# A change to a kernel

A Trainium2 kernel in raw Bass. Each change is traced through the code before it is run; then its result is given, and at the end why.

## The inputs

From the reference program:

~~~python
D_MODEL = 1024
BATCH = 1
SEQ = 256
DEPTH = 2
POOL_WINDOWS = (2, 4, 8, 16)
POOL_GROUPS = len(POOL_WINDOWS)
POOL_GROUP_DIM = D_MODEL // POOL_GROUPS
POOL_WIDTH = POOL_GROUPS * POOL_GROUP_DIM
ATTN_GROUPS = ((128, 1), (512, 4), (2048, 16))
HEADS_PER_GROUP = 4
N_HEADS = HEADS_PER_GROUP * len(ATTN_GROUPS)
HEAD_DIM = D_MODEL // 8
ATTN_WIDTH = N_HEADS * HEAD_DIM
ATTN_OUT = HEADS_PER_GROUP * HEAD_DIM
Q_BLOCK = 64
NEG_INF = -1e30
N_BUCKETS = 32
MAX_DISTANCE = 1024
D_FF = ((8 * D_MODEL // 3 + 255) // 256) * 256
CONV_WIDTH = 3
EPS = 1e-6
SPLITS = [int(s) for s in np.cumsum([POOL_WIDTH, ATTN_WIDTH, ATTN_WIDTH, ATTN_WIDTH, D_MODEL])]
IN_WIDTH = POOL_WIDTH + 3 * ATTN_WIDTH + 2 * D_MODEL
DEPTH_2 = 1
GRID_W = 64
CTX_LEN = 256
HEAD_DIM_2 = D_MODEL // 16
A_HEADS = 4
B_HEADS = 4
C_HEADS = 8
A_WIDTH = A_HEADS * HEAD_DIM_2
B_WIDTH = B_HEADS * HEAD_DIM_2
C_WIDTH = C_HEADS * HEAD_DIM_2
MIX_WIDTH = A_WIDTH + B_WIDTH + C_WIDTH
HGRN_CHUNK = 16
def setup_inputs(seed=0):
    out = dict(first_inputs(seed))
    for name, value in second_inputs(seed + 1).items():
        if name != "x":
            out[name + "_2"] = value
    return out
def setup_inputs(seed=0):
    import zlib
    import numpy as np
    out = dict(_drawn_inputs(seed))
    spreads = {}
    factors = {'pool_scale': 3.872,
     'norm1': 3.139,
     'conv_b': 17.528,
     'rel_bias': 2.947,
     'norm1_gain_2': 7.641,
     'norm2_gain_2': 36.6,
     'b_ada_2': 2.704,
     'hgrn_gn_gain_2': 64.0,
     'rwkv_w_up_2': 32.208,
     'rwkv_a0_2': 8.0,
     'rwkv_kk_scale_2': 64.0,
     'rwkv_k_a_2': 8.0,
     'rwkv_ln_gain_2': 64.0,
     'rwkv_ln_bias_2': 64.0,
     'na_q_gain_2': 64.0,
     'na_k_gain_2': 64.0,
     'na_rpb_2': 64.0,
     'b_router_group_2': 51.848,
     'b_router_expert_2': 64.0,
     'norm2': 5.626,
     'ctx_2': 3.043,
     'c_ctx_2': 4.304,
     'rwkv_w0_2': 8.0}
    for name, (base, spread) in spreads.items():
        noise = np.random.default_rng([zlib.crc32(name.encode()), seed]).standard_normal(out[name].shape)
        drawn = base * np.exp(spread * noise) if base else spread * noise
        out[name] = jnp.asarray(drawn.astype(out[name].dtype))
    for name, factor in factors.items():
        out[name] = (out[name] * factor).astype(out[name].dtype)
    return out
~~~

## The kernel

This version passes the check below. Parts that the changes do not touch are left out, as marked.

~~~python
from contextlib import ExitStack
import numpy as np
import concourse.bass as bass
from concourse import mybir
F32 = mybir.dt.float32
U32 = mybir.dt.uint32
ALU = mybir.AluOpType
ACT = mybir.ActivationFunctionType
AX_X = mybir.AxisListType.X
P = 128
D = 1024
KT = D // P
S = 256
ST = S // P
# ... lines 15 to 37 left out
    jobs = [("x1", j, "dve") for j in range(4)]
# ... lines 39 to 145 left out
N_EXP, PER_GROUP, MG, D_EXP = 32, 8, 4, 512
QUAD = 4
SLOTS_E = P // QUAD
TURNS = N_EXP // QUAD
TURN_BLOCKS = 3 * QUAD
# ... lines 151 to 232 left out
def second_plan():
    both = ("act", "dve")
    jobs = [("vec", 0, "dve")]
# ... lines 236 to 264 left out
            if 1 <= g < 17:
                jobs.append(("nt", g - 1, "act"))
            if g >= 2:
                jobs.append(("no", g - 2, "dve"))
        elif step == "group":
            jobs += group_jobs(*g)
    jobs += [("mt", j, "act") for j in range(3)]
    jobs += [("rc", 0, "dve")]
    jobs += [("st", i, "dve") for i in range(1, 7)]
    jobs += [("sa", j, "dve") for j in range(2)]
# ... lines 275 to 281 stand in the diff
assert len(JOB2) == len(JOBS2)
EMPTIED2 = {}
_count = {"act": 0, "dve": 0}
for _name, _j, _e in JOBS2:
    _count[_e] += 1
    EMPTIED2[(_name, _j)] = (_e, _count[_e])
def second_banks():
    order = [job[:2] for job in JOBS2 if job[0] != "wout"]
    for j, after in enumerate((("st", 3), ("st", 4), ("gg", 0), ("gg", 0))):
        order.insert(order.index(after) + 1 + (j == 3), ("wout", j))
# ... lines 292 to 304 left out
def second_constants():
# ... lines 306 to 326 left out
    pos = np.arange(S)
    inv = (np.float32(10000.0) ** (-np.arange(16, dtype=np.float32) / 16)).astype(np.float32)
    ang = np.concatenate([(pos // GRID_W).astype(np.float32)[:, None] * inv,
                          (pos % GRID_W).astype(np.float32)[:, None] * inv], axis=1)
# ... lines 331 to 344 left out
        pair = (s // (2 * b) == t // (2 * b)) & (s // b != t // b)
# ... lines 346 to 349 left out
    moe[:, P:2 * P] = 1.0
    moe[:, 2 * P:2 * P + S // SLOTS_E] = SLOTS_E * np.arange(S // SLOTS_E)
    moe[:, 2 * P + S // SLOTS_E:] = np.arange(SLOTS_E)
    return {"c2_base": base, "c2_attn": attn, "c2_levels": hg, "c2_moe": moe}
class Area:
    pass
class Chain:
    def __init__(self, eng, sem):
        self.eng, self.sem, self.base, self.n = eng, sem, 0, 0
    def __call__(self, ins):
# ... lines 360 to 366 stand in the diff
        def sb(name, shape, dt=F32):
            return ctx.enter_context(nc.sbuf_tensor(name, shape, dt))
        def sem(name):
            return ctx.enter_context(nc.semaphore(name))
        def rounded_views(*pieces):
            with ExitStack() as over:
                return [over.enter_context(nc.sbuf_tensor(name, shape, F32R if name[:3] != "gap" else F32))
                        for name, shape in pieces]
        F32R = mybir.dt.float32r
        [w_low] = rounded_views(("w_low", [P, SLOTS, BLOCK]))
# ... lines 377 to 380 left out
        ident = sb("ident", [P, P])
# ... lines 382 to 435 left out
        bank = [ctx.enter_context(nc.psum_tensor(f"bank{i}", [P, 512], F32)) for i in range(4)]
        ps_s = ctx.enter_context(nc.psum_tensor("ps_s", [P, 1024], F32))
        ps_t = ctx.enter_context(nc.psum_tensor("ps_t", [P, 1024], F32))
# ... lines 439 to 631 left out
        gsel, ge, gmx = part(ST, MG), part(ST, MG), part(ST)
        esel, eg, ee, emx = part(ST, MG, PER_GROUP), part(ST, PER_GROUP), part(ST, PER_GROUP), part(ST)
        sel1, sel2, m2, order = part(ST, PER_GROUP), part(ST, PER_GROUP), part(ST), part(PER_GROUP)
        sel = part(ST, N_EXP)
        over = part(S // SLOTS_E)
        most, sweeps_f = part(1), part(1)
        moe_c = part(2 * P + S // SLOTS_E)
        earlier, all_ones, sweep_from = moe_c[:, 0:P], moe_c[:, P:2 * P], moe_c[:, 2 * P:]
# ... lines 640 to 647 left out
        comb, posm = part(ST, N_EXP + QUAD), part(ST, N_EXP + QUAD)
        sweeps_i = part(1).bitcast(mybir.dt.int32)
        slot_no = part(SLOTS_E)
        pcol, ccol = part(ST, QUAD), part(ST, QUAD)
        pick, put = part(ST, P), part(ST, P)
# ... lines 653 to 657 left out
        banks8 = [b[:, :] for b in bank] + [ps_s[:, 0:512], ps_s[:, 512:1024], ps_t[:, 0:512], ps_t[:, 512:1024]]
        vec_in, early_in, base_in, late_in, mod_in = sem("vec_in"), sem("early_in"), sem("base_in"), sem("late_in"), sem("mod_in")
        rpb_in, rpb_out, nhank_in, moe_c_in, stored = sem("rpb_in"), sem("rpb_out"), sem("nhank_in"), sem("moe_c_in"), sem("stored")
        full2, moe_full, moe_used = sem("full2"), sem("moe_full"), sem("moe_used")
# ... lines 662 to 667 left out
        gexp_out, moe_sg, r3_ready = sem("gexp_out"), sem("moe_sg"), sem("r3_ready")
        xg_act, hidT_ready, rc_ready = sem("xg_act"), sem("hidT_ready"), sem("rc_ready")
        dve_emptied2 = sem("dve_emptied2")
        lb_ready, ms2, hn_ready = sem("lb_ready"), sem("ms2"), sem("hn_ready")
        ctx_ready, xs2_ready, mul_ready = sem("ctx_ready"), sem("xs2_ready"), sem("mul_ready")
        kc_ready, ksum_ready, xp_ready, lev_f = sem("kc_ready"), sem("ksum_ready"), sem("xp_ready"), sem("lev_f")
        hms_ready, mixa_ready = sem("hms_ready"), sem("mixa_ready")
        qk_turned, nneg_ready = sem("qk_turned"), sem("nneg_ready")
        reset_ready, kksq_ready, kn_ready, exp_in, group_ready = sem("reset_ready"), sem("kksq_ready"), sem("kn_ready"), sem("exp_in"), sem("group_ready")
        m0_done, mt_ready, state_ready = sem("m0_done"), sem("mt_ready"), sem("state_ready")
# ... lines 678 to 684 stand in the diff
        def wait_full2(eng, job):
            eng.wait_ge(full2, JOB2[job] + 1)
        def wait_emptied2(eng, job):
            who, n = EMPTIED2[job]
            eng.wait_ge(act_emptied2 if who == "act" else dve_emptied2, n)
        def wait_block2(eng, n):
            eng.wait_ge(loaded[SLOT2[n]], 16 * (NB1 // SLOTS + TURN2[n]))
        def expert_slot(m):
            return EXPERT_ORDER[m % SLOTS_X]
        def expert_block(m):
# ... lines 695 to 703 left out
        def turn(sw_, pair, odd, n, of):
            return sw_ * (TURNS * of) + pair * (2 * of) + (odd * of + n)
        def dispatched(sw_, pair, odd):
            return sw_ * TURNS + pair * 2 + (odd + 1)
# ... lines 708 to 718 left out
        def _(sp):
# ... lines 720 to 742 left out
            def flat(name, off, n, m):
                return bass.AP(tensor=d[name].tensor, offset=off, ap=[[m, n], [1, m]])
            def spread(name, off, n, parts=P):
                return bass.AP(tensor=d[name].tensor, offset=off, ap=[[0, parts], [1, n]])
            def mod_at(part_of, c, ap):
                at_ = (part_of // 2) * P * 512 + (part_of % 2) * 2 * SLOTS_E * 512 + c * 512
                return bass.AP(tensor=mod_dram.tensor, offset=at_, ap=ap)
            def bias_of_set(i):
                if i:
                    sp.wait_ge(mod_out, 16 * i)
                sp.dma_start(ada_sum, bass.AP(tensor=d["b_ada_2"].tensor, offset=ADA_COLS * i,
# ... lines 754 to 757 left out
            def early_load(j):
# ... lines 759 to 777 left out
                elif j == 4:
                    sp.dma_start(ctxb[:, :, :], d["ctx_2"][0].rearrange("(t p) n -> p t n", p=P)).then_inc(early_in, 16)
                    sp.dma_start(normf, spread("norm_f", 0, D)).then_inc(early_in, 16)
                    sp.dma_start(gain2, bass.AP(tensor=d["norm2_gain_2"].tensor, offset=0, ap=[[KT, P], [1, KT]]))\
# ... lines 782 to 789 left out
                elif j == 6:
                    sp.wait_ge(rpb_in, 16)
                    sp.dma_start(rpb_dram, rstage[:, :, :]).then_inc(rpb_out, 16)
                    for hd in range(2):
                        for dst, name in ((lng, "rwkv_ln_gain_2"), (lnb, "rwkv_ln_bias_2")):
                            sp.dma_start(dst[64 * hd:64 * hd + 64, :, :],
                                         bass.AP(tensor=d[name].tensor, offset=64 * hd, ap=[[0, 64], [P, 2], [1, 64]]))\
# ... lines 797 to 816 left out
            def gain_row(l, name):
                sp.dma_start(grow, bass.AP(tensor=d[name].tensor, offset=l * D, ap=[[0, P], [1, D]])).then_inc(gain_in, 16)
            for t in range(ST):
                sp.dma_start(h[:, t, :], d["x"][0, t * P:(t + 1) * P, :]).then_inc(h_in[t], 16)
            for n, (l, name, j) in enumerate(BLOCKS1):
# ... lines 822 to 837 left out
                if n == SLOTS - 1:
# ... lines 839 to 841 left out
                    sp.dma_start(inv[:, :, :], d["c_inv"].unsqueeze(0).broadcast_to([P, 4, S])).then_inc(inv_in, 16)
# ... lines 843 to 848 left out
                    for c, vec in enumerate(("c_2", "c_ctx_2")):
                        sp.dma_start(craw[:, c, :], bass.AP(tensor=d[vec].tensor, offset=0, ap=[[KT, P], [1, KT]]))\
# ... lines 851 to 854 left out
                if (l, name, j) == (0, "k", 1):
                    sp.wait_ge(tab_out, 16)
                    sp.dma_start(bias[:, :, :], bass.AP(tensor=tab_dram.tensor, offset=0,
# ... lines 858 to 874 left out
            for n in range(len(BLOCKS2)):
# ... lines 876 to 884 left out
                if n == 2:
                    sp.wait_ge(rpb_out, 16)
                    for q in range(2):
                        for r in range(6):
                            src = bass.AP(tensor=rpb_dram.tensor, offset=(1 - q + r) * P,
# ... lines 890 to 892 left out
            def load_pair(sw_, pair):
                for odd in range(2):
                    for b in range(TURN_BLOCKS):
                        m = odd * TURN_BLOCKS + b
                        which, c = b // QUAD, b % QUAD
                        s = expert_slot(m)
                        k = (2, 2, 1)[which]
                        src = gates_d[which][bass.ds(pair * (2 * QUAD) + odd * QUAD, QUAD)].rearrange("u (p k) n -> p u k n", p=P)
                        sp.wait_ge(moe_used, used_by(sw_, pair, m - SLOTS_X + 1))
                        sp.dma_start(expert_block(m).rearrange("p (u k n) -> p u k n", u=QUAD, k=k),
# ... lines 903 to 918 left out
        def _(pe):
# ... lines 920 to 922 left out
            def bias_table():
# ... lines 924 to 929 left out
                for l in range(DEPTH):
                    mm = pe.transpose(ps_s[:, 512 + l * VEC_ROWS:512 + (l + 1) * VEC_ROWS], rows[0:VEC_ROWS, l, :],
                                      ident[0:VEC_ROWS, 0:VEC_ROWS])
# ... lines 933 to 946 left out
            for l in range(DEPTH):
# ... lines 948 to 952 left out
                def x_job(name, j):
# ... lines 954 to 956 left out
                    for kk in range(4):
# ... lines 958 to 961 left out
                        else:
                            mm = pe.transpose(b[:, kk * P:(kk + 1) * P], xn[:, t, k * P:(k + 1) * P], ident[:, :])
                    mm.then_inc(bank_full, 1)
                def split_rows(name, j, xh, xl, tokens_out=False, low_ready=None, x_parts=None):
# ... lines 966 to 973 left out
                    for k in range(last + 1):
# ... lines 975 to 980 left out
                        for m, (ww, xx) in enumerate(((high, xh), (high, xl), (low, xh))):
                            for i in range(2):
                                part_of = slice(i * P, (i + 1) * P)
                                left, right = (xx[:, k, part_of], ww[:, k, :]) if tokens_out else \
                                    (ww[:, k, part_of], xx[:, k, :])
                                mm = pe.matmul(b[:, i * S:(i + 1) * S], left, right, start=k == 0 and m == 0 and i == 0,
                                               stop=k == last and m == 2, skip_group_check=True)
# ... lines 988 to 1007 left out
                def turn_probs(i):
# ... lines 1009 to 1011 left out
                    for k in range(NG * ST):
                        mm = pe.transpose(ps_t[:, k * P:(k + 1) * P], logit[:, i % 2, k * P:(k + 1) * P], ident[:, :])
# ... lines 1014 to 1081 left out
                for i in range(N_DOWN):
                    if l == DEPTH - 1 and i == 3:
                        wait_emptied(pe, l, ("up", FT - 1))
                        pe.wait_ge(vec_in, 16 * N_VEC2_DMA)
                        pe.transpose(bank2("vec", 0)[:, 0:N_VEC2], vrows[0:N_VEC2, :], ident[0:N_VEC2, 0:N_VEC2]).then_inc(full2, 1)
# ... lines 1087 to 1102 left out
            def fill(name, j):
                n = JOB2[(name, j)]
                assert n == done2[0], (name, j, JOBS2[done2[0]])
                done2[0] += 1
                return open_bank(name, j)
# ... lines 1108 to 1111 left out
            def mix_out(j, ks, last):
# ... lines 1113 to 1120 left out
                for k in ks:
                    mm = pe.matmul(b[:, :], mixT[:, k, t * P:(t + 1) * P], w2(B_WOUT + half)[:, k, :],
                                   start=not last and k == ks[0], stop=last and k == ks[-1], skip_group_check=True)
# ... lines 1124 to 1148 left out
            def turn4(name, j, src):
                b = fill(name, j)
                for kk_ in range(2):
                    for t in range(ST):
                        mm = pe.transpose(b[:, kk_ * S + t * P:kk_ * S + t * P + P], src(2 * j + kk_, t), ident[:, :])
                mm.then_inc(full2, 1)
            def heads64(b, chunks, lhs, rhs, start=True, stop=True, out=None, skip=False):
                for c in chunks:
                    for hd in range(2):
                        q = slice(64 * hd, 64 * hd + 64)
                        o = c if out is None else out(c)
                        mm = pe.matmul(b[q, 64 * o:64 * o + 64], lhs(q, c), rhs(q, c), start=start, stop=stop,
                                       skip_group_check=skip)
# ... lines 1162 to 1171 left out
            def level(name, j, par, parts):
                b = fill(name, j)
                q = slice(64 * par, 64 * par + 64)
# ... lines 1175 to 1178 left out
            idn = lambda q, c: ident[q, q]
# ... lines 1180 to 1182 left out
            def group_step(stage, g):
                dr, pr = g // 2, g % 2
                w = work[pr]
                if stage == "gates":
                    q = slice(64 * dr, 64 * dr + 64)
# ... lines 1188 to 1220 left out
                elif stage == "Psi":
                    wait_emptied2(pe, ("H", g))
                    b = fill("PS", g)
                    for c in every:
                        for hd in range(2):
                            q = slice(64 * hd, 64 * hd + 64)
# ... lines 1227 to 1244 left out
            def near(i):
                if i < 16:
                    hd, t = i // 2, i % 2
                    q = slice(64 * (hd % 2), 64 * (hd % 2) + 64)
# ... lines 1249 to 1251 left out
                if 1 <= i < 17:
                    b = fill("nt", i - 1)
                    pe.wait_ge(nprob_ready, i)
                    for k in range(4):
                        mm = pe.transpose(b[:, k * P:(k + 1) * P], nL[:, (i - 1) % 2, k * P:(k + 1) * P], ident[:, :])
# ... lines 1257 to 1265 left out
            for step, g in MIXER_STEPS:
                if step == "proj":
                    project(*g)
                elif step == "carry":
                    pe.wait_ge(kc_ready, 2)
                    for dr in range(2):
                        b = fill("kcT", dr)
                        for t in range(ST):
                            for pr in range(2):
                                mm = pe.transpose(b[:, t * A_W + pr * P:t * A_W + (pr + 1) * P],
                                                  Kd[:, dr, pr, t * P:(t + 1) * P], ident[:, :])
# ... lines 1277 to 1301 left out
                elif step == "hsum":
# ... lines 1303 to 1307 left out
                    for t in range(ST):
                        b = fill("ho", t)
                        for pr in range(2):
                            for dr in range(2):
                                pe.matmul(b[:, pr * P:(pr + 1) * P], Qd[:, dr, pr, t * P:(t + 1) * P], hst[:, dr, pr, :],
                                          start=dr == 0, stop=False, skip_group_check=True)
                            for hd in (2 * pr, 2 * pr + 1):
                                o = b[:, hd * 64:hd * 64 + 64]
                                pe.matmul(o, AT[:, hd % 2, t, pr, :], ai[:, t, hd * 64:hd * 64 + 64], start=False, stop=False,
                                          skip_group_check=True)
                                mm = pe.matmul(o, ATx[:, hd % 2, 1 - t, pr, :], ai[:, 1 - t, hd * 64:hd * 64 + 64],
                                               start=False, stop=True, skip_group_check=True)
# ... lines 1320 to 1380 left out
            for i in range(1, 7):
                b = fill("st", i)
                for g in range(4):
                    c = step_chunks(i)[g // 2]
                    for hd in range(2):
                        q = slice(64 * hd, 64 * hd + 64)
# ... lines 1387 to 1393 left out
            for dr in range(2):
                b = fill("sa", dr)
                for pr in range(2):
                    g = 2 * dr + pr
                    for c in lat:
                        i = 4 + (c if dr == 0 else 3 - c)
                        for hd in range(2):
                            q = slice(64 * hd, 64 * hd + 64)
# ... lines 1402 to 1406 left out
            for pr in range(2):
                for c in lat:
                    for hd in range(2):
                        q = slice(64 * hd, 64 * hd + 64)
# ... lines 1411 to 1420 left out
            for pr in range(2):
                for c in lat:
                    for hd in range(2):
                        q = slice(64 * hd, 64 * hd + 64)
# ... lines 1425 to 1429 left out
            for pr in range(2):
                for c in lat:
                    for hd in range(2):
                        q = slice(64 * hd, 64 * hd + 64)
# ... lines 1434 to 1443 left out
            def turn_h(j):
# ... lines 1445 to 1447 left out
                for kk in range(4):
                    k = 4 * half + kk
                    mm = pe.transpose(b[:, kk * P:(kk + 1) * P], h[:, t, k * P:(k + 1) * P], ident[:, :])
                mm.then_inc(full2, 1)
            def route(b, j):
                half, t = j // 2, j % 2
                wait_emptied2(pe, ("hx", j))
                for kk in range(4):
                    k = 4 * half + kk
                    mm = pe.matmul(b[:, t * 36:(t + 1) * 36], h2T[:, k, t * P:(t + 1) * P], wr[:, k, :],
                                   start=j == 0 and kk == 0, stop=half == 1 and kk == 3, skip_group_check=True)
                return mm
            mix_out(0, (2, 3), True)
            mix_out(1, (2, 3), True)
            turn_h(0)
            mix_out(2, (2, 3), True)
            turn_h(1)
            mix_out(3, (2, 3), True)
# ... lines 1466 to 1492 stand in the diff
                        for t in range(ST):
                            mm = pe.matmul(banks8[j][:, i * P:(i + 1) * P], xs[:, t, k * P:(k + 1) * P], pick[:, t, :],
# ... lines 1495 to 1507 stand in the diff
                        for u in range(QUAD):
                            q = slice(SLOTS_E * u, SLOTS_E * (u + 1))
                            mm = pe.matmul(banks8[2 + which][q, :], xg[:, k, q], ww[:, u, k % 2, :], start=k == 0,
                                           stop=k == KT - 1)
                    mm.then_inc(moe_used, 1)
                pe.wait_ge(moe_hid, turn(sw_, pair, odd, 1, 1))
                for k in range(D_EXP // P):
                    mm = pe.transpose(banks8[4][:, k * P:(k + 1) * P], hid[:, k::D_EXP // P], ident[:, :])
                mm.then_inc(moe_full, 1)
                pe.wait_ge(hidT_ready, turn(sw_, pair, odd, 1, 1))
                for k in range(D_EXP // P):
                    m = m0 + 2 * QUAD + k
                    pe.wait_ge(loaded[expert_slot(m)], expert_loads(sw_, pair, m))
                    ww = expert_block(m).rearrange("p (u n) -> p u n", u=QUAD)
                    for half in range(2):
                        for u in range(QUAD):
                            q = slice(SLOTS_E * u, SLOTS_E * (u + 1))
                            mm = pe.matmul(banks8[5 + half][q, :], hidT[:, k, q], ww[:, u, half * 512:(half + 1) * 512],
                                           start=k == 0, stop=k == D_EXP // P - 1)
                    mm.then_inc(moe_used, 1)
                for j in range(4):
                    half, t = j // 2, j % 2
                    if t == 0:
                        pe.wait_ge(yg_dve, turn(sw_, pair, odd, half + 1, 2))
                    pe.matmul(banks8[BACK[j]], putT[:, t, :], yg[:, half * 512:(half + 1) * 512], start=True, stop=True)\
                        .then_inc(moe_full, 1)
            pe.wait_ge(rt_done, 1)
            sweeps = pe.value_load(sweeps_i[0:1, 0:1], min_val=1, max_val=S // SLOTS_E)
            with pe.Fori(0, sweeps) as sw_:
                with pe.Fori(0, TURNS // 2) as pair:
                    for odd in range(2):
                        expert_turn(sw_, pair, odd)
        @block.scalar
        def _(act_eng):
            a = act_eng
            a.dma_start(grow[0:1, :], bass.AP(tensor=d["norm1"].tensor, offset=0, ap=[[0, 1], [1, D]])).then_inc(gain_in, 16)
            a.dma_start(ident[:, :], d["c_ident"]).then_inc(ident_in, 16)
# ... lines 1545 to 1555 left out
            def first_part(k):
                c = slice(4 * k, 4 * k + 4)
# ... lines 1558 to 1570 left out
            for l in range(DEPTH):
# ... lines 1572 to 1594 left out
                else:
                    for j in range(4):
                        t, half = j // 2, j % 2
                        c = slice(half * 512, (half + 1) * 512)
# ... lines 1599 to 1649 left out
                for j in range(4):
# ... lines 1651 to 1654 left out
                    for t in range(ST):
                        c = slice(j * HALF, (j + 1) * HALF)
# ... lines 1657 to 1698 left out
            for j in range(4):
                t, c = j // 2, slice((j % 2) * 512, (j % 2 + 1) * 512)
# ... lines 1701 to 1707 left out
            def full_bank(job):
                wait_full2(a, job)
                return bank2(*job)
            def x2_evac(name, dst, w, mul, add):
                for j in (0, 2):
                    b = full_bank((name, j))
# ... lines 1714 to 1718 left out
            def take(job, dst, func=ACT.Copy, scale=1.0, n=512, split=None):
                b = full_bank(job)[:, 0:n]
# ... lines 1721 to 1726 left out
            def project(name, j):
                if name == "aq":
                    take((name, j), aq[:, :, :], split=2)
                elif name in ("ff", "fb"):
                    f, kx = (fF, kF) if name == "ff" else (fB, kB)
                    b = full_bank((name, j))
# ... lines 1733 to 1740 left out
                elif name == "b":
                    b = full_bank((name, j))
# ... lines 1743 to 1757 left out
            def group_step(stage, g):
                dr, pr = g // 2, g % 2
                w = work[pr]
                if stage == "gates":
                    for name, dst, vec in (("wz", w.sw, "rwkv_w0_2"), ("az", w.aa, "rwkv_a0_2")):
                        c = VEC2[vec][0] + g
                        b = full_bank((name, g))
# ... lines 1765 to 1784 left out
                elif stage == "H":
                    b = full_bank(("H", g))
# ... lines 1787 to 1868 left out
            def expert_turn(sw_, pair, odd):
                m0 = odd * TURN_BLOCKS
                a.wait_ge(moe_full, turn(sw_, pair, odd, 1, 8))
# ... lines 1872 to 1875 left out
                a.wait_ge(moe_full, turn(sw_, pair, odd, 3, 8))
                a.activation(putT[:, :, :].rearrange("p t s -> p (t s)"), banks8[7][:, 0:ST * P], ACT.Copy)
                a.wait_ge(moe_used, used_by(sw_, pair, m0 + QUAD))
                a.activation(sg, banks8[2], ACT.Silu).then_inc(moe_sg, 1)
                a.wait_ge(moe_full, turn(sw_, pair, odd, 4, 8))
                a.activation(hidT[:, :, :].rearrange("p k s -> p (k s)"), banks8[4], ACT.Copy).then_inc(hidT_ready, 1)
# ... lines 1882 to 1888 left out
        def _(v):
# ... lines 1890 to 1905 left out
            def second_vectors():
                wait_full2(v, ("vec", 0))
                v.tensor_copy(cols2, bank2("vec", 0)[:, 0:N_VEC2]).then_inc(dve_emptied2, 1)
# ... lines 1909 to 2157 left out
            def full_bank(job):
                wait_full2(v, job)
                return bank2(*job)
            def x2_evac(name, dst, mul, add):
                for j in (1, 3):
# ... lines 2163 to 2166 left out
                    ins.then_inc(dve_emptied2, 1)
# ... lines 2168 to 2179 left out
            def shift(j):
                b = full_bank(("b", j))
# ... lines 2182 to 2193 left out
                ins.then_inc(dve_emptied2, 1)
            def level_f(n):
# ... lines 2196 to 2201 left out
                if n <= len(LEVELS):
# ... lines 2203 to 2205 left out
                    for r in range(2):
                        shape = [P, S // (2 * bw), bw]
                        chain(v.tensor_tensor(x[:, r, :, 0, :], x[:, r, :, 0, :],
                                              ip[:, r, :, 1, bw - 1:bw].broadcast_to(shape), ALU.mult))
                        chain(v.tensor_tensor(ip[:, r, :, 1, :], ip[:, r, :, 1, :],
                                              ip[:, r, :, 0, bw - 1:bw].broadcast_to(shape), ALU.mult))
            at3 = [AT[:, par, :, :, :].rearrange("p t r s -> p (t r) s") for par in range(2)]
            def near(i):
                if i < 16:
                    hd, t = i // 2, i % 2
                    o = 64 + 3 * (i % 4)
                    b = full_bank(("ns", i))
# ... lines 2218 to 2224 left out
                    v.tensor_scalar(L[:, S:T2], b[:, S:T2], H2 ** -0.5, None, ALU.mult).then_inc(dve_emptied2, 1)
                    wait_emptied2(v, ("ns", i))
                    chain(v.tensor_reduce(st[:, o + 2:o + 3], L, AX_X, ALU.max))
                    v.tensor_scalar(st[:, o:o + 1], st[:, o + 2:o + 3], -1.0, None, ALU.mult).then_inc(nneg_ready, 1)
                if i >= 2:
# ... lines 2230 to 2233 left out
                    b = full_bank(("no", i - 2))
                    v.tensor_scalar(mixtok[:, t, A_W + 64 * hd:A_W + 64 * hd + 64], b[:, 0:64], st[:, o + 2:o + 3], None,
                                    ALU.mult).then_inc(dve_emptied2, 1)
            def mask(m, dr, n=NCH):
                return rw_mask[:, 9 * dr + m:9 * dr + m + 1, :].broadcast_to([P, n, 64])
            def b3(job):
                return full_bank(job).rearrange("p (c t) -> p c t", t=64)
            idb = id64.unsqueeze(1).broadcast_to([P, NCH, 64])
            def group_step(stage, g):
                dr, pr = g // 2, g % 2
                w = work[pr]
                if stage == "gates":
# ... lines 2246 to 2255 left out
                    v.tensor_tensor(w.kapt[:, :, :], cc3, cc3[:, :, e:e + 1].broadcast_to([P, NCH, CH]), ALU.subtract)\
# ... lines 2257 to 2277 left out
                elif stage == "products":
                    v.tensor_tensor(w.LT[:, :, :], b3(("LT", g)), mask(0, dr), ALU.mult).then_inc(dve_emptied2, 1)
# ... lines 2280 to 2284 left out
                    v.tensor_tensor(w.X[:, :, :], idb, w.X[:, :, :], ALU.subtract).then_inc(dve_emptied2, 1)
                    wait_emptied2(v, ("L1", g))
                    v.tensor_tensor(w.MT[:, :, :], w.LT[:, :, :], mask(3, dr), ALU.mult).then_inc(mt_ready, 1)
                    v.tensor_tensor(w.M2T[:, :, :], b3(("M2T", g)), mask(0, dr), ALU.mult).then_inc(dve_emptied2, 1)
                    v.tensor_tensor(NN[:, g, :, :, :].rearrange("p a c t -> p (a c) t"), b3(("NN", g)), mask(1, dr), ALU.mult)\
                        .then_inc(dve_emptied2, 1)
                elif stage == "H":
                    chain(v.tensor_tensor(PhiT[:, g, :, :], idb, w.dend.unsqueeze(2).broadcast_to([P, NCH, 64]), ALU.mult))
                    v.tensor_tensor(PhiT[:, g, :, :], PhiT[:, g, :, :], b3(("PH", g)), ALU.subtract)\
                        .then_inc(dve_emptied2, 1)
# ... lines 2295 to 2299 left out
                elif stage[0] == "X":
                    n = int(stage[-1])
                    if n < 5:
                        v.tensor_tensor(w.X[:, :, :], w.X[:, :, :], b3(("XU", 8 * g + n)), ALU.subtract)\
                            .then_inc(dve_emptied2, 1)
                    v.tensor_tensor(w.XT[:, :, :], w.XT[:, :, :], b3(("XTU", 8 * g + n)), ALU.subtract)\
                        .then_inc(dve_emptied2, 1)
# ... lines 2307 to 2309 left out
            for step, g in MIXER_STEPS:
                if step == "proj" and g[0] == "b":
                    shift(g[1])
                elif step == "carry":
# ... lines 2314 to 2334 left out
                    for j in range(2):
                        b = full_bank(("hs", j))
                        v.tensor_tensor(hst[:, j, :, :], b[:, 0:A_W].rearrange("p (r m) -> p r m", r=2),
                                        ones_blk.unsqueeze(1).broadcast_to([P, 2, P]), ALU.mult).then_inc(dve_emptied2, 1)
                elif step == "diag":
                    for par in range(2):
                        b = full_bank(("diag", par))
                        v.tensor_copy(at3[par], b.rearrange("p (h s) -> p h s", h=4)).then_inc(dve_emptied2, 1)
                    wait_emptied2(v, ("diag", 1))
                elif step == "level":
                    level_f(g + 1)
                    for j in range(4):
# ... lines 2347 to 2349 left out
                        b = full_bank(("lev", 4 * g + j))
                        v.copy_predicated(at3[par], hg_mask[:, 2 * g + dr:2 * g + dr + 1, :].broadcast_to([P, 4, P]),
                                          b.rearrange("p (h s) -> p h s", h=4)).then_inc(dve_emptied2, 1)
                elif step == "cross":
                    level_f(len(LEVELS) + 1)
                elif step == "hout":
                    v.wait_ge(hsq_ready, 1)
                    chain(v.tensor_reduce(st[:, 32:40], hsq[:, :, :].rearrange("p t (h d) -> p (t h) d", d=64), AX_X, ALU.add))
# ... lines 2358 to 2361 left out
                    chain(v.tensor_tensor(hv, hv, st[:, 32:40].unsqueeze(2).broadcast_to([P, 8, 64]), ALU.mult))
                    chain(v.tensor_tensor(ho[:, :, :], ho[:, :, :], hgain.unsqueeze(1).broadcast_to([P, ST, A_W]), ALU.mult))
                    v.tensor_tensor(mixtok[:, :, 0:A_W], ho[:, :, :], ag[:, :, :], ALU.mult).then_inc(mixa_ready, 1)
                    v.wait_ge(mixa_ready, 1)
                elif step == "window":
                    b = full_bank(("nb", g))
                    v.tensor_tensor(nbias[:, g, :, :], b[:, 0:384].rearrange("p (r c) -> p r c", r=6),
                                    win.unsqueeze(1).broadcast_to([P, 6, 64]), ALU.add).then_inc(dve_emptied2, 1)
                elif step == "qsum":
                    for j, dst in enumerate((nst[0:8, 0, :], nst[0:8, 1:3, :].rearrange("p a s -> p (a s)"))):
                        b = full_bank(("qs", j))
                        v.tensor_scalar(dst, b[0:8, 0:S * (j + 1)], 1.0 / 64, EPS, ALU.mult, ALU.add).then_inc(dve_emptied2, 1)
# ... lines 2374 to 2380 left out
                elif step == "qnorm":
                    v.wait_ge(nroot_ready, 1)
                    v.reciprocal(nst[0:8, :, :], nst[0:8, :, :]).then_inc(nrec_ready, 1)
                    for j in range(6):
                        x = cq[:, 2 * j:2 * j + 2, :].rearrange("p a s -> p (a s)") if j < 2 else ck[:, j - 2, :]
                        v.scalar_tensor_tensor(x, x, col("na_q_gain_2" if j < 2 else "na_k_gain_2", 0), full_bank(("qn", j)),
                                               ALU.mult, ALU.mult).then_inc(dve_emptied2, 1)
                    wait_emptied2(v, ("qn", 5))
                elif step == "rope":
                    x = (cq, cq, ck, ck)[g][:, 2 * (g % 2):2 * (g % 2) + 2, 0:S]
                    tr = nrot[:, 0:2, :]
                    b = full_bank(("rope", g)).rearrange("p (i s) -> p i s", i=2)
                    chain(v.tensor_tensor(tr, b, sin.unsqueeze(1).broadcast_to([P, 2, S]), ALU.mult))
                    chain(v.tensor_tensor(x, x, cos.unsqueeze(1).broadcast_to([P, 2, S]), ALU.mult))
                    v.tensor_tensor(x, x, tr, ALU.add).then_inc(dve_emptied2, 1)
# ... lines 2396 to 2398 left out
                elif step == "knorm":
                    for pr in range(2):
                        v.tensor_scalar(kk_sq[pr], full_bank(("kn", pr)), 1e-24, None, ALU.max).then_inc(dve_emptied2, 1)
# ... lines 2402 to 2409 left out
                elif step == "bstart":
                    v.memset(ones, 1.0)
                    wrs = work[0].tmp2[:, 0:KT * 36].rearrange("p (k n) -> p k n", k=KT)
                    chain(v.tensor_tensor(wrs, wr[:, :, :], col("mod_moe", 0, 8).unsqueeze(2).broadcast_to([P, KT, 36]), ALU.mult))
                    chain(v.tensor_reduce(wr_sum, wrs.rearrange("p k n -> p n k"), AX_X, ALU.add))
                    v.tensor_tensor(wr[:, :, :], wr[:, :, :], mul_rt.unsqueeze(2).broadcast_to([P, KT, 36]), ALU.mult)\
# ... lines 2416 to 2428 left out
            v.tensor_tensor(rbias[:, 0:36], full_bank(("rc", 0))[:, 0:36], rbias[:, 0:36], ALU.add).then_inc(dve_emptied2, 1)
# ... lines 2430 to 2437 left out
            for i in range(1, 7):
                b = full_bank(("st", i))[:, 0:256].rearrange("p (g t) -> p g t", g=4)
# ... lines 2440 to 2445 left out
                ins.then_inc(dve_emptied2, 1)
            for dr in range(2):
                v.tensor_tensor(nSA[:, 2 * dr:2 * dr + 2, :, :], Hn[:, 2 * dr:2 * dr + 2, :, :],
                                full_bank(("sa", dr)).rearrange("p (g c t) -> p g c t", g=2, c=LCH), ALU.subtract)\
                    .then_inc(dve_emptied2, 1)
# ... lines 2451 to 2457 left out
            s8 = lambda x: x.unsqueeze(2).broadcast_to([P, 8, 64])
            g4 = lambda x: x.unsqueeze(2).broadcast_to([P, 2, LCH, 64])
# ... lines 2460 to 2462 left out
            chain(v.tensor_reduce(st[:, 48:56], yv, AX_X, ALU.add))
# ... lines 2464 to 2466 left out
            chain(v.tensor_reduce(st[:, 32:40], ysq[:, :, :], AX_X, ALU.add))
# ... lines 2468 to 2471 left out
            for r in range(2):
                chain(v.tensor_tensor(y4[:, r, :, :], y4[:, r, :, :], lng[:, r:r + 1, :].broadcast_to([P, LCH, 64]), ALU.mult))
                chain(v.tensor_tensor(y4[:, r, :, :], y4[:, r, :, :], lnb[:, r:r + 1, :].broadcast_to([P, LCH, 64]), ALU.add))
                chain(v.tensor_tensor(ysq[:, 4 * r:4 * r + 4, :], vtk[:, r, 0:LCH, :],
                                      bo[:, 4 * r:4 * r + 4].unsqueeze(2).broadcast_to([P, LCH, 64]), ALU.mult))
# ... lines 2477 to 2480 left out
            for j in range(4):
                half, t = j // 2, j % 2
                tm = mixtok[:, :, :].rearrange("p t n -> p (t n)")[:, 0:512]
                c = slice(half * 512, half * 512 + 512)
                chain(v.tensor_tensor(tm, full_bank(("wout", j)), gmix[:, c], ALU.mult))
                v.tensor_tensor(h[:, t, c], h[:, t, c], tm, ALU.add).then_inc(dve_emptied2, 1)
# ... lines 2487 to 2492 left out
            chain(v.tensor_reduce(st[:, 12:14], st[:, 40:44].rearrange("p (t c) -> p t c", t=ST), AX_X, ALU.add))
# ... lines 2494 to 2497 left out
            b = full_bank(("rt", 0))
# ... lines 2499 to 2501 left out
            ins.then_inc(dve_emptied2, 1)
            wait_emptied2(v, ("rt", 0))
            v.memset(st[:, 61:62], 0.0).then_inc(moe_used, 1)
            gl, el = rl[:, :, 0:MG], rl[:, :, MG:36].rearrange("p t (g e) -> p t g e", g=MG)
            def b2(x, n):
                return x.unsqueeze(2).broadcast_to([P, ST, n])
            def first_max(dst, src, mx, n):
                chain(v.tensor_reduce(mx, src, AX_X, ALU.max))
                chain(v.tensor_tensor(dst, src, b2(mx, n), ALU.is_equal))
                chain(v.tensor_tensor(dst, dst, order[:, 8 - n:8].unsqueeze(1).broadcast_to([P, ST, n]), ALU.mult))
                chain(v.tensor_reduce(m2, dst, AX_X, ALU.max))
                chain(v.tensor_tensor(dst, dst, b2(m2, n), ALU.is_equal))
            first_max(gsel, gl, gmx, MG)
            chain(v.tensor_tensor(ge, gl, b2(gmx, MG), ALU.subtract))
            for t in range(ST):
                chain(v.tensor_tensor(esel[:, t, :, :], el[:, t, :, :],
                                      gsel[:, t, :].unsqueeze(2).broadcast_to([P, MG, PER_GROUP]), ALU.mult))
            chain(v.tensor_reduce(eg, esel[:, :, :, :].rearrange("p t g e -> p t e g"), AX_X, ALU.add))
            first_max(sel1, eg, emx, PER_GROUP)
            chain(v.tensor_tensor(ee, eg, b2(emx, PER_GROUP), ALU.subtract))
            v.scalar_tensor_tensor(eg, sel1, NEG, eg, ALU.mult, ALU.add).then_inc(gexp_in, 1)
# ... lines 2523 to 2528 stand in the diff
            chain(v.tensor_tensor(ee, ee, sel1, ALU.mult))
            chain(v.tensor_reduce(emx, ee, AX_X, ALU.add))
            chain(v.reciprocal(emx, emx))
            chain(v.tensor_tensor(emx, emx, gmx, ALU.mult))
            chain(v.tensor_tensor(ee, ee, b2(emx, PER_GROUP), ALU.mult))
            for t in range(ST):
# ... lines 2535 to 2563 stand in the diff
                                          of_quad(ccol[:, t, :]), ALU.mult)
# ... lines 2565 to 2573 stand in the diff
                v.wait_ge(moe_full, turn(sw_, pair, odd, 2, 8))
                for i in range(4):
                    ins = v.tensor_scalar(xg[:, 4 + i, :], banks8[1][:, i * P:(i + 1) * P], mulT[:, 2, 4 + i:5 + i],
                                          mod2[:, 0, 4 + i:5 + i], ALU.mult, ALU.add)
                ins.then_inc(xg_dve, 1)
                v.wait_ge(moe_used, used_by(sw_, pair, m0 + 2 * QUAD))
                v.wait_ge(moe_sg, turn(sw_, pair, odd, 1, 1))
# ... lines 2581 to 2587 stand in the diff
                    c = slice(half * 512, (half + 1) * 512)
                    v.tensor_tensor(yg[:, c], banks8[5 + half], gmoe[:, c], ALU.mult).then_inc(yg_dve, 1)
                for j in range(4):
                    half, t = j // 2, j % 2
                    hv = h[:, t, half * 512:half * 512 + 512]
                    v.wait_ge(moe_full, turn(sw_, pair, odd, 5 + j, 8))
                    v.tensor_tensor(hv, hv, banks8[BACK[j]], ALU.add).then_inc(y_done, 1)
                v.wait_ge(y_done, turn(sw_, pair, odd, 8, 4))
            v.wait_ge(rt_done, 1)
            sweeps = v.value_load(sweeps_i[0:1, 0:1], min_val=1, max_val=S // SLOTS_E)
            per_sweep = 1 + TURNS * DISPATCH_CHAIN
            with v.Fori(0, sweeps) as sw_:
                with v.Fori(0, TURNS // 2) as pair:
                    for odd in range(2):
                        expert_turn(sw_, pair, odd)
                chain.base, chain.n = sw_ * per_sweep + (second + TURNS * DISPATCH_CHAIN), 0
                chain(v.tensor_scalar(posm[:, :, :], posm[:, :, :], -float(SLOTS_E), None, ALU.add))
        @block.gpsimd
        def _(g_eng):
# ... lines 2607 to 2609 left out
            for l in range(DEPTH):
                wait_emptied(g_eng, l, ("u", 3))
                for g, window in enumerate(POOL_WINDOWS):
# ... lines 2613 to 2621 left out
                    chain(g_eng.tensor_tensor(dst[:, :, 0:S], src[:, :, o:o + S],
                                              inv[:, g:g + 1, :].broadcast_to([P, 2, S]), ALU.mult))
# ... lines 2624 to 2644 left out
            for n in range(len(LEVELS) + 2):
# ... lines 2646 to 2651 left out
                if n <= len(LEVELS):
# ... lines 2653 to 2655 left out
                    for r in range(2):
                        shape = [P, S // (2 * bw), bw]
                        chain(g_eng.tensor_tensor(x[:, r, :, 1, :], x[:, r, :, 1, :],
                                                  ip[:, r, :, 0, 0:1].broadcast_to(shape), ALU.mult))
                        chain(g_eng.tensor_tensor(ip[:, r, :, 0, :], ip[:, r, :, 0, :],
                                                  ip[:, r, :, 1, 0:1].broadcast_to(shape), ALU.mult))
# ... lines 2662 to 2680 left out
~~~

## The check

Each version is built for the chip and then run in the instruction-level simulator with its race detector on. The run must end, and the outputs must be finite and agree with the reference within bounds. A version can fail by a data race, a semaphore race, a deadlock, NaN or inf, wrong values, a read of memory that it has not written, or a refusal by the build. The simulator fills memory that was never written with NaN and refuses most reads of bytes that still belong to an earlier tile.

## Change 1, to the kernel above

~~~diff
--- before.py
+++ after.py
@@ -275,7 +275,7 @@
     jobs += [("y", 0, "act"), ("bon", 0, "act"), ("gg", 0, "act"), ("bT", 0, "act")]
     jobs += [("wout", 0, "dve"), ("wout", 1, "dve"), ("hx", 0, "act"), ("wout", 2, "dve"), ("hx", 1, "act"), ("wout", 3, "dve"),
              ("hx", 2, "act"), ("hx", 3, "act")]
-    jobs += [("rt", 0, "dve"), ("pos", 0, "dve")]
+    jobs += [("rt", 0, "dve"), ("tot", 0, "dve"), ("pos", 0, "dve")]
     return jobs
 JOBS2 = second_plan()
 JOB2 = {(name, j): n for n, (name, j, _) in enumerate(JOBS2)}
@@ -360,7 +360,7 @@
         self.n += 1
         ins.then_inc(self.sem, 1)
         self.eng.wait_ge(self.sem, self.base + self.n)
-DISPATCH_CHAIN = 3
+DISPATCH_CHAIN = 2
 def build(nc, d, out):
     ctx = ExitStack()
     with ctx:
@@ -678,7 +678,7 @@
         bonus_in, ycent_ready, yms_ready, yb_ready = sem("bonus_in"), sem("ycent_ready"), sem("yms_ready"), sem("yb_ready")
         xs3_ready, gexp_in, rt_done = sem("xs3_ready"), sem("gexp_in"), sem("rt_done")
         moe_hid, y_done, sel_ready = sem("moe_hid"), sem("y_done"), sem("sel_ready")
-        disp_ready, xg_dve, yg_dve = sem("disp_ready"), sem("xg_dve"), sem("yg_dve")
+        disp_ready, pick_ready, xg_dve, yg_dve = sem("disp_ready"), sem("pick_ready"), sem("xg_dve"), sem("yg_dve")
         rstage_zero, fk_ready, lev_b, mask_ready = sem("rstage_zero"), sem("fk_ready"), sem("lev_b"), sem("mask_ready")
         def bank2(name, j):
             return banks8[BANK2[(name, j)]]
@@ -1466,27 +1466,29 @@
             turn_h(2)
             rt = open_bank("rt", 0)
             route(rt, 0)
+            route(rt, 1)
             turn_h(3)
-            for j in range(1, 4):
+            for j in range(2, 4):
                 mm = route(rt, j)
             assert done2[0] == JOB2[("rt", 0)]
             done2[0] += 1
             mm.then_inc(full2, 1)
             pe.wait_ge(moe_c_in, 32)
             pe.wait_ge(sel_ready, 1)
+            b = fill("tot", 0)
+            pe.matmul(b[:, 0:N_EXP], all_ones, sel[:, 0, :], start=True, stop=False)
+            pe.matmul(b[:, 0:N_EXP], all_ones, sel[:, 1, :], start=False, stop=True).then_inc(full2, 1)
             b = fill("pos", 0)
             both_t = sel[:, :, :].rearrange("p t e -> p (t e)")
             pe.matmul(b[:, 0:2 * N_EXP], earlier, both_t, start=True, stop=False, skip_group_check=True)
-            pe.matmul(b[:, N_EXP:2 * N_EXP], all_ones, sel[:, 0, :], start=False, stop=True, skip_group_check=True)
-            pe.matmul(b[:, 2 * N_EXP:3 * N_EXP], all_ones, sel[:, 0, :], start=False, stop=False, skip_group_check=True)
-            pe.matmul(b[:, 2 * N_EXP:3 * N_EXP], all_ones, sel[:, 1, :], start=False, stop=True, skip_group_check=True)\
+            pe.matmul(b[:, N_EXP:2 * N_EXP], all_ones, sel[:, 0, :], start=False, stop=True, skip_group_check=True)\
                 .then_inc(full2, 1)
             assert done2[0] == len(JOBS2)
             def expert_turn(sw_, pair, odd):
                 m0 = odd * TURN_BLOCKS
                 if odd == 0:
                     pe.wait_ge(xs3_ready, 2)
-                pe.wait_ge(disp_ready, dispatched(sw_, pair, odd))
+                pe.wait_ge(pick_ready, dispatched(sw_, pair, odd))
                 for j in range(2):
                     for i in range(4):
                         k = 4 * j + i
@@ -1495,13 +1497,15 @@
                                            start=t == 0, stop=t == ST - 1)
                     mm.then_inc(moe_full, 1)
                 pe.wait_ge(y_done, turn(sw_, pair, odd, 4, 4))
-                for t in range(ST):
-                    mm = pe.transpose(banks8[7][:, t * P:(t + 1) * P], put[:, t, :], ident[:, :])
-                mm.then_inc(moe_full, 1)
                 pe.wait_ge(xg_act, turn(sw_, pair, odd, 1, 1))
-                pe.wait_ge(xg_dve, turn(sw_, pair, odd, 1, 1))
                 for m in range(2 * QUAD):
                     which, c = m // QUAD, m % QUAD
+                    if m == 2:
+                        pe.wait_ge(disp_ready, dispatched(sw_, pair, odd))
+                        for t in range(ST):
+                            mm = pe.transpose(banks8[7][:, t * P:(t + 1) * P], put[:, t, :], ident[:, :])
+                        mm.then_inc(moe_full, 1)
+                        pe.wait_ge(xg_dve, turn(sw_, pair, odd, 1, 1))
                     pe.wait_ge(loaded[expert_slot(m0 + m)], expert_loads(sw_, pair, m0 + m))
                     ww = expert_block(m0 + m).rearrange("p (u k n) -> p u k n", u=QUAD, k=2)
                     for k in (2 * c, 2 * c + 1):
@@ -2523,6 +2527,11 @@
             v.wait_ge(gexp_in, 1)
             first_max(sel2, eg, emx, PER_GROUP)
             chain(v.tensor_tensor(sel1, sel1, sel2, ALU.add))
+            for t in range(ST):
+                ins = v.tensor_tensor(sel[:, t, :].rearrange("p (g e) -> p g e", g=MG),
+                                      gsel[:, t, :].unsqueeze(2).broadcast_to([P, MG, PER_GROUP]),
+                                      sel1[:, t, :].unsqueeze(1).broadcast_to([P, MG, PER_GROUP]), ALU.mult)
+            ins.then_inc(sel_ready, 1)
             v.wait_ge(gexp_out, 1)
             chain(v.tensor_reduce(gmx, ge, AX_X, ALU.add))
             chain(v.reciprocal(gmx, gmx))
@@ -2535,29 +2544,29 @@
                 chain(v.tensor_tensor(comb[:, t, 0:N_EXP].rearrange("p (g e) -> p g e", g=MG),
                                       gsel[:, t, :].unsqueeze(2).broadcast_to([P, MG, PER_GROUP]),
                                       ee[:, t, :].unsqueeze(1).broadcast_to([P, MG, PER_GROUP]), ALU.mult))
-            v.tensor_scalar(sel[:, :, :], comb[:, :, 0:N_EXP], 0.0, None, ALU.is_gt).then_inc(sel_ready, 1)
-            v.wait_ge(sel_ready, 1)
-            b = full_bank(("pos", 0))
-            chain(v.tensor_reduce(most, b[:, 2 * N_EXP:3 * N_EXP], AX_X, ALU.max))
-            chain(v.tensor_scalar(over, sweep_from, most, None, ALU.is_lt))
+            chain(v.tensor_copy(comb[:, :, N_EXP:], comb[:, :, 0:QUAD]))
+            chain(v.tensor_reduce(most, full_bank(("tot", 0))[:, 0:N_EXP], AX_X, ALU.max))
+            v.tensor_scalar(over, sweep_from, most, None, ALU.is_lt).then_inc(dve_emptied2, 1)
+            wait_emptied2(v, ("tot", 0))
             chain(v.tensor_reduce(sweeps_f, over, AX_X, ALU.add))
             v.tensor_copy(sweeps_i, sweeps_f).then_inc(rt_done, 1)
+            b = full_bank(("pos", 0))
             chain(v.scalar_tensor_tensor(posm[:, :, 0:N_EXP], b[:, 0:2 * N_EXP].rearrange("p (t e) -> p t e", t=ST), 1.0,
                                          sel[:, :, :], ALU.add, ALU.mult))
             v.tensor_scalar(posm[:, :, 0:N_EXP], posm[:, :, 0:N_EXP], -1.0, None, ALU.add).then_inc(dve_emptied2, 1)
             wait_emptied2(v, ("pos", 0))
-            chain(v.tensor_copy(comb[:, :, N_EXP:], comb[:, :, 0:QUAD]))
             chain(v.tensor_scalar(posm[:, :, N_EXP:], posm[:, :, 0:QUAD], -float(SLOTS_E), None, ALU.add))
             def of_quad(x):
                 return x.unsqueeze(2).broadcast_to([P, QUAD, SLOTS_E])
             slots = slot_no.unsqueeze(1).broadcast_to([P, QUAD, SLOTS_E])
-            def dispatch(first):
-                chain(v.tensor_copy(ccol[:, :, :], comb[:, :, first]))
+            def dispatch(first, n):
                 chain(v.tensor_copy(pcol[:, :, :], posm[:, :, first]))
                 for t in range(ST):
                     ins = v.tensor_tensor(pick[:, t, :].rearrange("p (u s) -> p u s", u=QUAD), slots,
                                           of_quad(pcol[:, t, :]), ALU.is_equal)
-                chain(ins)
+                ins.then_inc(pick_ready, 1)
+                chain(v.tensor_copy(ccol[:, :, :], comb[:, :, first]))
+                v.wait_ge(pick_ready, n)
                 for t in range(ST):
                     ins = v.tensor_tensor(put[:, t, :].rearrange("p (u s) -> p u s", u=QUAD),
                                           pick[:, t, :].rearrange("p (u s) -> p u s", u=QUAD),
@@ -2565,9 +2574,9 @@
                 ins.then_inc(disp_ready, 1)
             v.memset(pick[:, 0, 0:1], 0.0).then_inc(y_done, 4)
             v.wait_ge(y_done, 4)
-            dispatch(slice(0, QUAD))
             v.wait_ge(xs3_ready, 2)
             v.memset(order[:, 0:1], 0.0).then_inc(moe_used, 1)
+            dispatch(slice(0, QUAD), 1)
             second = chain.base + chain.n
             def expert_turn(sw_, pair, odd):
                 m0 = odd * TURN_BLOCKS
@@ -2581,7 +2590,7 @@
                 v.tensor_tensor(hid, banks8[3], sg, ALU.mult).then_inc(moe_hid, 1)
                 chain.base = sw_ * per_sweep + pair * (2 * DISPATCH_CHAIN) + (second + odd * DISPATCH_CHAIN)
                 chain.n = 0
-                dispatch(bass.ds(pair * (2 * QUAD) + (odd + 1) * QUAD, QUAD))
+                dispatch(bass.ds(pair * (2 * QUAD) + (odd + 1) * QUAD, QUAD), dispatched(sw_, pair, odd + 1))
                 assert chain.n == DISPATCH_CHAIN
                 v.wait_ge(moe_used, used_by(sw_, pair, m0 + TURN_BLOCKS))
                 for half in range(2):
~~~

### Trace

1. Hunks in order.
- `second_plan`: job `("tot", 0, "dve")` between `rt` and `pos`; touches JOB2, EMPTIED2, the bank order.
- `DISPATCH_CHAIN` 3 to 2.
- New semaphore `pick_ready`.
- PE routing: `route(rt, 1)` moves ahead of `turn_h(3)`; the totals leave the `pos` bank for a `tot` bank.
- PE `expert_turn`: the gather waits on `pick_ready`; the `put` transposes into bank 7 and the `disp_ready` and `xg_dve` waits move to `m == 2`.
- DVE routing: `sel` is a product of `gsel` and `sel1`, issued before the `gexp_out` wait.
- DVE counting: `most`, `over`, `sweeps_i` come from `tot`, ahead of `pos`; the `comb` tail copy moves up.
- `dispatch(first, n)`: `pick` first with `pick_ready`, then `ccol`, then `put`.
- The `order` memset (`moe_used`) now precedes the first dispatch.
- The loop's dispatch call passes n.

2. Job order and counts. Do PE, the plan and the DVE agree? `route(rt, 1)` does no `fill`; it waits for `("hx", 1)`, and `turn_h(1)` was issued earlier. `turn_h(3)` still fills before `done2[0] += 1` for `rt`. Then come `fill("tot", 0)` and `fill("pos", 0)`, matching the plan. Each gives one `full2`. On the DVE the `dve_emptied2` increments come from the `rt` evacuation, then `over`, then `posm`, matching EMPTIED2. Counts close. The bank assignment and `open_bank` are left out; `tot` and `pos` are both opened through `fill`, so through `open_bank`.

3. Moving `route(rt, 1)`. Does accumulation survive? Only `j == 0 and kk == 0` has `start`. j = 1 writes columns 36:72 and j = 3 adds there later. `turn_h(3)` in between writes the `hx` bank. The first write to 36:72 finds clear bits and overwrites, as the PSUM page of the Trainium skill states for a matmul without first_mm. If `hx` 3 shared the `rt` bank, `turn_h(3)` would already have hit `rt` open after `route(rt, 0)`; the change adds no open interval.

4. `tot` and `pos` values. `tot` is all_ones times sel[0], `start=True`, plus all_ones times sel[1] over the same 32 columns: 32-column totals in all partitions. `pos` starts over 64 columns and adds all_ones times sel[0] at 32:64, whose bits are set. Columns 64:96 are no longer written; does anything read them? `most` now reads `full_bank(("tot", 0))[:, 0:N_EXP]`, and the posm operand reads 0:64. No stale read.

5. `sel`. Is it right and ready? `chain(... sel1, sel1, sel2, ALU.add)` ends with a wait, and `gsel` was chained earlier. `eg` has `sel1 * NEG` added, so `sel2` picks another entry; values are 0 or 1. Shapes are [P, 4, 8] on both sides, the form used for `comb`. The second write increments `sel_ready`; both are on one queue, strict FIFO per the TensorE page. PE waits for `sel_ready` and then for nothing of `comb`. The DVE read of `sel` in posm has lost its direct wait: `full_bank(("pos", 0))` waits on PE work that itself waited on `sel_ready`, so it is ordered. What the bytes of `sel` held before is fixed in left-out lines; printed lines write `gsel` and `esel` of the same group even earlier.

6. Counting chain. `most` is a chained reduce, then the scalar operand of `over`. `over` is followed by `wait_emptied2(v, ("tot", 0))` before its reduce, and that reduce is chained before `sweeps_i`. `sweep_from` lies in `moe_c`, loaded before PE passes `moe_c_in >= 32`, hence before `tot` is full. `rt_done` now fires before `pos` is evacuated. Could an engine enter the loop and overwrite that bank? PE needs `pick_ready >= 1` for its first write, and the first `pick` is issued after `wait_emptied2(v, ("pos", 0))`. ACT waits for `moe_full`. Closed for the printed engines.

7. `dispatch` arithmetic. Chained: `pcol` and `ccol`, two, so the assert holds. Base in the loop: sw*17 + pair*4 + second + odd*2, with per_sweep = 1 + 8*2 = 17. sw 0: pair 0 odd 0 gives second, odd 1 gives second + 2, pair 3 odd 1 gives second + 14, ending at second + 16; the posm step uses second + 17. Sweep 1 begins at second + 17. Exact.
`pick_ready`: first dispatch 1; turn (0, 0, 0) makes 2 and waits dispatched(0, 0, 1) = 2; (0, 3, 1) makes 9 and waits 0 + 6 + 3 = 9; sweep 1 turn 0 on PE waits 8 + 1 = 9. Exact. It has one incrementing engine.

8. Reads inside `dispatch`. `pick` reads `pcol`, chained. `put` reads `pick` after `wait_ge(pick_ready, n)` and `ccol` after its chain. The last turn reads columns 32:36; the `comb` tail copy comes after chained `comb` writes, and the `posm` tail is chained before the first dispatch.

9. Overwrites. `pick`: may the DVE rewrite it while PE gathers? The DVE passed `moe_full` turn count 2, so gathers have finished. `put`: PE transposes it at `m == 2`; the DVE passed `moe_used, used_by(sw_, pair, m0 + 2 * QUAD)`, which stands after m = 7, and matmuls complete in program order. So old `put`, and the `ccol` it used, are free. The transposes also wait on `disp_ready` before reading.

10. Moved `xg_dve`. m = 0, 1 give k = 0..3; the DVE writes `xg[:, 4 + i, :]`, 4..7. m = 2 begins at k = 4, after the wait. m = 8-type gate index `which = 1` comes later still. The ACT part is left out, but the DVE half fixes the complement 0..3, guarded by `xg_act`.

11. `moe_full` order and deadlock. Increments: gathers 1, 2; put 3; hid 4; back 5..8, unchanged. ACT gives `xg_act` after 1 and then waits for 3. PE reaches 3 after m = 0, 1, which need loads, `xg_act` and the older `y_done`; loads wait on older `moe_used`. `disp_ready` for this turn came from the previous turn's DVE work, or the first dispatch. No cycle. Bank 7: the previous `putT` read precedes ACT's `hidT_ready`, which PE waited on; `y_done` guards any back use. Bank 2 was read by `sg` before `moe_sg`, `hid`, `moe_hid`, which PE waited on.

12. `moe_used` has two incrementers. PE's first increment, at m = 0, formerly followed `xg_dve`, hence the DVE memset. Now it follows only `pick_ready` and `xg_act`. Can PE's increment overtake the memset's? The memset of `order` precedes `dispatch(slice(0, QUAD), 1)`, and `pick_ready` rises behind it on the DVE FIFO, with a chain wait between. Ordered.

13. Earlier release. Does the memset free expert slots that the first dispatch still reads? That dispatch uses `comb`, `posm`, `slot_no`, `pcol`, `ccol`, `pick`, `put`, all used again in every loop turn with loads running. Routing scratch was read by chained operations before. `xs3_ready >= 2` still precedes it, and PE needs that wait itself, so no new cycle.

14. Weighing. No printed line fails. The riskiest new access is PE's m = 0 increment of `moe_used` and its early matmuls before `xg_dve`, closed by the memset placed ahead of the dispatch that raises `pick_ready` and by k = 0..3 coming from ACT. Residual doubt lies in the left-out bank map and overlays of `sel`. The version is forecast to pass.

Verdict before the run: it passes the check (chance of passing: 87 in 100).

### Result

The version passed the check. It also gave the right result on a Trainium2 chip.

## Why change 1 passed

A near version failed with a semaphore race:

~~~text
SemaphoreRace: PE (I-11309) increments semaphore 187:moe_used from 12 to 13 and is not ordered after SP (I-427)'s wait for it >= 12, which can be met by DVE (I-15314) (incremented it to 12) and also by this update: on hardware the wait may pass after either.
~~~

From that version to this one:

~~~diff
--- before.py
+++ after.py
@@ -2575,7 +2575,7 @@
             v.memset(pick[:, 0, 0:1], 0.0).then_inc(y_done, 4)
             v.wait_ge(y_done, 4)
-            dispatch(slice(0, QUAD), 1)
             v.wait_ge(xs3_ready, 2)
             v.memset(order[:, 0:1], 0.0).then_inc(moe_used, 1)
+            dispatch(slice(0, QUAD), 1)
             second = chain.base + chain.n
             def expert_turn(sw_, pair, odd):
~~~

`moe_used` is raised by DVE memsets and by PE's expert turns, so every increment of PE's expert turns must come after the last DVE one or after the waits that count it. The old PE code waited for `xg_dve` ahead of all its turns' increments; the DVE raises `xg_dve` inside the loop, behind the memset. Now that wait stands at `m == 2`, and PE's first `moe_used` increment, at the end of `m == 0`, needs `rt_done`, `pick_ready`, `xs3_ready`, `y_done`, `xg_act` and its loads; of these the DVE raises `rt_done` and the first 4 of `y_done` ahead of the memset, so they do not order PE behind it.

What keeps it right is `v.memset(order[:, 0:1], 0.0).then_inc(moe_used, 1)` standing before `dispatch(slice(0, QUAD), 1)`. `pick_ready` first rises in that dispatch, behind the memset and a chained copy; the skill's TensorE page calls the DVE queue strict FIFO. PE's first gather waits on `pick_ready`, so the memset's increment always comes first.

The near version dispatched before the memset. `pick_ready` could then release PE while the memset was pending. Its message shows this: SP's wait for `>= 12` "can be met by DVE (I-15314)" and also by PE's update. The deciding rule is the message's: an increment must be ordered after any earlier wait that it could meet, or after the increments which that wait counts.

The trace in hindsight. Step 12 decided it: it asked whether PE's increment can overtake the memset's and closed it with the memset ahead of `pick_ready`; the near message names the same two increments, the DVE's and PE's. Its phrase "only `pick_ready` and `xg_act`" leaves out `rt_done`, `xs3_ready`, `y_done` and the loads, which does not alter the conclusion.

Step 10 has a false phrase, "m = 8-type gate index `which = 1`": the loop is `range(2 * QUAD)`, so m ends at 7 and `which` is 1 for m = 4 to 7. The conclusion about k stands. Step 6's "now" is also wrong: in the old code `rt_done` already fired before `posm` emptied the `pos` bank; what is new is that it no longer waits for `pos` to be full. Its answer about the bank stands.

Steps 2 (`open_bank`, bank map), 5 (earlier bytes of `sel`), 9 (`used_by`) and 10 (ACT's half of `xg`) rested on left-out lines; the result settles those doubts for this version, in the simulator and by the right result on the chip.

To carry over. When a wait is moved later on one engine, check which increments of a shared semaphore it used to hold back, and find the remaining wait that orders them behind the other engine's increment or behind the waits that count it.
